# A change to a kernel

A Trainium2 kernel in raw Bass. Each change is traced through the code before it is run; then its result is given, and at the end why.

## The inputs

From the reference program:

~~~python
D_MODEL = 1024
BATCH = 1
SEQ = 2048
DEPTH = 1
MIX_WIDTH = D_MODEL
RET_WIDTH = MIX_WIDTH // 2
CONV_WIDTH = MIX_WIDTH - RET_WIDTH
RET_HEADS = 4
RET_HEAD_DIM = RET_WIDTH // RET_HEADS
CHUNK = 128
CONV_KERNEL = 31
MEM_LEN = 256
XATTN_HEADS = 4
XATTN_HEAD_DIM = D_MODEL // XATTN_HEADS
D_FF = 4 * D_MODEL
ROPE_THETA = 10000.0
EPS = 1e-6
IN_COLS = 4 * RET_WIDTH + 2 * CONV_WIDTH
kernel_name = "hybrid_retention_conformer_xattn_block"
_drawn_inputs = setup_inputs
def setup_inputs(seed: int = 0) -> dict:
    key = jax.random.key(seed)
    ks = jax.random.split(key, 24)
    f32 = jnp.float32
    def nrm(k, shape, scale):
        return jax.random.normal(k, shape, f32) * scale
    def gain(k, shape):
        return 1.0 + 0.05 * jax.random.normal(k, shape, f32)
    g0 = 1.0 - 2.0 ** (-5.0 - np.arange(RET_HEADS, dtype=np.float32))
    base_logit = jnp.asarray(np.log(g0) - np.log1p(-g0), f32)
    return {
        "x": jax.random.normal(ks[0], (BATCH, SEQ, D_MODEL), f32),
        "mem": jax.random.normal(ks[1], (BATCH, MEM_LEN, D_MODEL), f32),
        "positions": jnp.broadcast_to(jnp.arange(SEQ, dtype=jnp.int32), (BATCH, SEQ)),
        "mix_norm_w": gain(ks[2], (DEPTH, D_MODEL)),
        "w_in": nrm(ks[3], (DEPTH, D_MODEL, IN_COLS), D_MODEL ** -0.5),
        "ret_decay_f": base_logit[None] + 0.1 * jax.random.normal(ks[4], (DEPTH, RET_HEADS), f32),
        "ret_decay_b": base_logit[None] + 0.1 * jax.random.normal(ks[5], (DEPTH, RET_HEADS), f32),
        "ret_gn_w": gain(ks[6], (DEPTH, RET_WIDTH)),
        "ret_gn_b": nrm(ks[7], (DEPTH, RET_WIDTH), 0.02),
        "conv_w": nrm(ks[8], (DEPTH, CONV_KERNEL, 1, CONV_WIDTH), CONV_KERNEL ** -0.5),
        "conv_b": nrm(ks[9], (DEPTH, CONV_WIDTH), 0.02),
        "conv_ln_w": gain(ks[10], (DEPTH, CONV_WIDTH)),
        "conv_ln_b": nrm(ks[11], (DEPTH, CONV_WIDTH), 0.02),
        "w_out": nrm(ks[12], (DEPTH, MIX_WIDTH, D_MODEL), MIX_WIDTH ** -0.5),
        "xattn_norm_w": gain(ks[13], (DEPTH, D_MODEL)),
        "mem_norm_w": gain(ks[14], (DEPTH, D_MODEL)),
        "w_xq": nrm(ks[15], (DEPTH, D_MODEL, D_MODEL), D_MODEL ** -0.5),
        "w_xkv": nrm(ks[16], (DEPTH, D_MODEL, 2 * D_MODEL), D_MODEL ** -0.5),
        "w_xo": nrm(ks[17], (DEPTH, D_MODEL, D_MODEL), D_MODEL ** -0.5),
        "mlp_norm_w": gain(ks[18], (DEPTH, D_MODEL)),
        "w_ff1": nrm(ks[19], (DEPTH, D_MODEL, D_FF), D_MODEL ** -0.5),
        "w_ff2": nrm(ks[20], (DEPTH, D_FF, D_MODEL), D_FF ** -0.5),
        "final_norm_w": gain(ks[21], (D_MODEL,)),
    }
def setup_inputs(seed=0):
    import zlib
    import numpy as np
    out = dict(_drawn_inputs(seed))
    spreads = {}
    factors = {'ret_gn_w': 2.829,
     'ret_gn_b': 7.245,
     'conv_b': 3.812,
     'conv_ln_b': 6.903,
     'xattn_norm_w': 8.0,
     'mem_norm_w': 8.0,
     'mlp_norm_w': 6.601}
    for name, (base, spread) in spreads.items():
        noise = np.random.default_rng([zlib.crc32(name.encode()), seed]).standard_normal(out[name].shape)
        drawn = base * np.exp(spread * noise) if base else spread * noise
        out[name] = __import__('jax').numpy.asarray(drawn.astype(out[name].dtype))
    for name, factor in factors.items():
        out[name] = (out[name] * factor).astype(out[name].dtype)
    return out
~~~

## The kernel

This version passes the check below. Parts that the changes do not touch are left out, as marked.

~~~python
from contextlib import ExitStack
import numpy as np
import concourse.bass as bass
from concourse import mybir
F32 = mybir.dt.float32
F32R = mybir.dt.float32r
I32 = mybir.dt.int32
ALU = mybir.AluOpType
ACT = mybir.ActivationFunctionType
AX = mybir.AxisListType
P = 128
ROPE_THETA = 10000.0
# ... lines 13 to 15 left out
def build(nc, x, mem, positions, mix_norm_w, w_in, ret_decay_f, ret_decay_b, ret_gn_w, ret_gn_b,
          conv_w, conv_b, conv_ln_w, conv_ln_b, w_out, xattn_norm_w, mem_norm_w,
          w_xq, w_xkv, w_xo, mlp_norm_w, w_ff1, w_ff2, final_norm_w, rope_freq, out):
    S, D = x.shape[1], x.shape[2]
    M = mem.shape[1]
    KT = D // P
    NC = 512
    NS = S // NC
    HALF = S // 2
    NH = HALF // NC
    R = ret_gn_w.shape[1]
    CW = conv_b.shape[1]
    CT = CW // P
    TAPS = conv_w.shape[1]
    PAD = TAPS // 2
    HEADS = ret_decay_f.shape[1]
    HD = R // HEADS
    CH = S // P
    XH = 4
    XHD = D // XH
    FF = w_ff1.shape[2]
    FG = FF // D
    KSCALE = float(HD) ** -0.5
    XSCALE = float(XHD) ** -0.5
    assert HD == P and CT == HEADS == XH == NS == 4 and KT == 8 and NH == 2 and M == 2 * P and TAPS == 31
# ... lines 41 to 47 stand in the diff
        GP += {"O": 0, "M": 0, "T": 2}.get(item[0], 1)
    SLOT = {"b": 0, "V0": 1, "a": 1, "V1": 0, "q": 0, "O0": 1, "k": 1, "O1": 0, "v": 0, "K0": 1, "Q0": 1, "g": 1, "K1": 0, "Q1": 0}
    NTH = {name: [m for m in SLOT if SLOT[m] == s].index(name) for name, s in SLOT.items()}
    FILLS = 7
    SPLIT = {name: i for i, name in enumerate(m for m in SLOT if m[0] != "Q")}
# ... lines 53 to 67 left out
    conv_d = nc.dram_tensor("conv_d", [CT, P, S], F32).ap()
# ... lines 69 to 73 left out
    with es:
        def sem(name):
            return es.enter_context(nc.semaphore(name))
# ... lines 77 to 82 left out
        taps = alloc(es, "taps", [P, TAPS * CT], F32)
# ... lines 84 to 101 left out
        ps = es.enter_context(nc.psum_tensor("ps", [P, 8, NC], F32))
        with ExitStack() as s1:
# ... lines 104 to 113 left out
            vhl = alloc(s1, "vhl", [P, 2, 2, M], F32R)
            with ExitStack() as over:
                khl = alloc(over, "khl", [P, 2, 2, M], F32R)
# ... lines 117 to 126 left out
            pst = alloc(s1, "pst", [P, 2, 2, NC], F32R)
            st = alloc(s1, "st", [P, NS, NC], F32)
        with ExitStack() as s2:
            def b2(name, shape=(P, S), dt=F32):
                return alloc(s2, name, list(shape), dt)
            qb_, qsb = b2("q_in"), b2("q_sw")
            st_b = b2("st_b", (P, CH, P))
            k_rot_b = b2("k_rot")
            q_rot_b = b2("q_rot")
            k_tok = b2("k_tok", (P, CH, P))
            q_f, q_b = b2("q_f"), b2("q_b")
            v_f, v_b = b2("v_f", (P, CH, P)), b2("v_b", (P, CH, P))
            st_f = b2("st_f", (P, CH, P))
            v_tok = b2("v_tok", (P, CH, P))
            sT = b2("sT", (P, CH, P))
            yn = sT
            y_b = b2("y_b", (P, NS, NC))
            gb = b2("g_in")
            cr = b2("cr", (P, NC))
            xi_f, xi_b = b2("xi_f", (P, HEADS, P)), b2("xi_b", (P, HEADS, P))
# ... lines 147 to 156 stand in the diff
            cvs = (cv_even, cv_odd)
            cv_w = b2("cv_w", (P, 2, NC))
            yv, yr = b2("yv", (P, CH)), b2("yr", (P, CH))
        with ExitStack() as s3:
            def b3(name, shape, dt=F32, stack=s3):
# ... lines 162 to 179 left out
            Y_AT = [0, 1, 2, 4, 3, 7, 6, 5]
            DOWN = (3, 2, 1, 0)
# ... lines 182 to 197 left out
        xt_mm, hi0, xt_free = sem("xt_mm"), sem("hi0"), sem("xt_free")
        pad_ok = sem("pad_ok")
        conv_step, acc_st = sem("conv_step"), sem("acc_st")
        st_st = [sem(f"st_st{n}") for n in range(NS)]
        kv_hi = sem("kv_hi")
# ... lines 203 to 212 stand in the diff
            eng.wait_ge(bank_free, g + 1 + G0)
        def bank_left(eng, c, item, extra=0):
            g = GI[item] + extra
            eng.wait_ge(proj_free[g % 4], PB * c + g // 4 + 1)
        def wait_alone(eng, which, value):
            eng.wait_ge(which, value)
            eng.sem_inc(passed, 1)
# ... lines 220 to 224 left out
        def start_at_one(eng, *semaphores):
            for which in semaphores:
                eng.sem_inc(which, 1)
        block = es.enter_context(nc.Block())
        l_q, l_qs, l_k, l_ks, l_v, l_g = (sem(n) for n in ("l_q", "l_qs", "l_k", "l_ks", "l_v", "l_g"))
        tab_in, tab, tab_sin, tab_st = (sem(n) for n in ("tab_in", "tab", "tab_sin", "tab_st"))
        dec_in, iot, dec_dve, dec_act = (sem(n) for n in ("dec_in", "iot", "dec_dve", "dec_act"))
        l_sin, l_cos, dpos, dlin, zero_st = sem("l_sin"), sem("l_cos"), sem("dpos"), sem("dlin"), sem("zero_st")
        p_qs, p_ks, p_qc, p_kc, p_qf = sem("p_qs"), sem("p_ks"), sem("p_qc"), sem("p_kc"), sem("p_qf")
        r_q, r_k, q_rot, k_rot = sem("r_q"), sem("r_k"), sem("q_rotd"), sem("k_rotd")
# ... lines 235 to 237 left out
        s_mm, s_ev, y_mm, y_sq = sem("s_mm"), sem("s_ev"), sem("y_mm"), sem("y_sq")
# ... lines 239 to 246 left out
        ysp_hi, ysp_lo = sem("ysp_hi"), sem("ysp_lo")
# ... lines 248 to 258 left out
        def _(sp):
# ... lines 260 to 262 left out
            def load_x(n):
                for t in range(4):
                    at = n * NC + t * P
                    sp.dma_start(xt[:, n % 2, t, :], x[0, at:at + P, :]).then_inc(x_in[n % 2][t], 16)
# ... lines 267 to 277 left out
            def conv_store(c):
                wait_alone(sp, conv_step, 1 + TAPS * c + TAPS)
                sp.dma_start(conv_d[c], acc[:, :]).then_inc(acc_st, 16)
            def proj_loads(c):
# ... lines 282 to 292 left out
                rows_of(0, w_xo[0, bass.ds((2 * c + 1) * P, P), :])
# ... lines 294 to 296 left out
                columns(1, w_xkv[0, :, bass.ds(2 * c * P, P)])
                split_of(c, "K0")
                columns(1, w_xq[0, :, bass.ds(2 * c * P, P)])
                split_of(c, "v")
                columns(0, w_xkv[0, :, bass.ds((2 * c + 1) * P, P)])
                sp.wait_ge(mm_done, GP * c + GI["T0"] + 2)
                columns(1, in_cols(c, "g"))
                split_of(c, "K1")
                columns(0, w_xq[0, :, bass.ds((2 * c + 1) * P, P)])
# ... lines 306 to 310 left out
            sp.dma_start(dec[:, 0, :], ret_decay_f[0:1, :].to_broadcast([P, HEADS])).then_inc(dec_in, 16)
            sp.dma_start(dec[:, 1, :], ret_decay_b[0:1, :].to_broadcast([P, HEADS])).then_inc(dec_in, 16)
# ... lines 313 to 317 left out
            with sp.Fori(1, HEADS) as c:
                sp.wait_ge(mm_done, GP * (c - 1) + GI["T1"] + 2)
# ... lines 320 to 322 left out
                conv_store(c - 1)
# ... lines 324 to 327 left out
            def load_ks(h):
                sp.dma_start(ksb[0:H2, :], proj_d[4 + h, H2:P]).then_inc(l_ks, 16)
                sp.dma_start(ksb[H2:P, :], proj_d[4 + h, 0:H2]).then_inc(l_ks, 16)
            def load_v(h):
                sp.dma_start(vb[:, :], proj_d[8 + h]).then_inc(l_v, 16)
            def load_q(h):
                sp.dma_start(qb_[:, :], proj_d[h]).then_inc(l_q, 16)
# ... lines 335 to 347 left out
            for n in range(NS):
                sp.wait_ge(st_st[n], 1 + 16 * 4)
            sp.wait_ge(dec_dve, DEC_LIN)
            load_ks(0)
            sp.wait_ge(tab_st, 1 + 32 * HEADS)
            sp.wait_ge(mm_done, GP * (HEADS - 1) + GI["K1"] + 1)
            sp.dma_start(sin_t[:, :], tab_d[0]).then_inc(l_sin, 16)
# ... lines 355 to 371 stand in the diff
            sp.wait_ge(phase, 5 * 1)
            sp.wait_ge(k_rot, 1)
            load_k(1)
            load_ks(1)
# ... lines 376 to 383 left out
            for h in range(HEADS):
# ... lines 385 to 416 left out
                sp.wait_ge(c_out, CT * (h + 1))
                sp.dma_start(conv_chunk(y_d[HEADS:HEADS + CT], h), cvs[h % 2][:, :, :]).then_inc(c_st, 16)
# ... lines 419 to 470 left out
        def _(pool):
# ... lines 472 to 480 left out
            def split_weights(j, full, slot, used, which=mm_done):
# ... lines 482 to 484 left out
                pool.tensor_scalar(whi[:, slot, :, :], wraw[:, slot, :, :], 1.0, 0.0, ALU.mult, ALU.add).then_inc(w_hi, 1)
                pool.wait_ge(w_hi, j + 1)
                pool.tensor_tensor(wlo[:, slot, :, :], wraw[:, slot, :, :], whi[:, slot, :, :],
                                   ALU.subtract).then_inc(w_ready, 1)
# ... lines 489 to 500 left out
            def proj_splits(c):
# ... lines 502 to 505 left out
                proj_split(c, "k", 1 + 2 * c + 1, o_mm)
                proj_split(c, "O1", done(c, "q3"))
                wait_alone(pool, v_cen, KT * c + KT)
                proj_split(c, "v", 1 + 2 * c + 2, o_mm)
                proj_split(c, "K0", done(c, "k3"))
                proj_split(c, "g", 1 + 2 * c + 1, m_mm)
                proj_split(c, "K1", done(c, "v3"))
            proj_splits(0)
            with pool.Fori(1, HEADS) as c:
                proj_split(c, "b", 1 + 2 * c, m_mm)
                proj_split(c, "V0", done(c - 1, "g3"))
                proj_splits(c)
            leave_phase(pool)
            def swapped_k(h):
                pool.wait_ge(l_ks, 32 * h + 32)
                pool.tensor_tensor(ksb[:, :], ksb[:, :], sin_t[:, :], ALU.mult).then_inc(p_ks, 1)
            def swapped_q(h):
                pool.wait_ge(l_qs, 32 * h + 32)
                pool.tensor_tensor(qsb[:, :], qsb[:, :], sin_t[:, :], ALU.mult).then_inc(p_qs, 1)
            def straight_k(h):
                pool.wait_ge(l_k, 16 * h + 16)
                pool.tensor_tensor(kb_[:, :], kb_[:, :], cos_t[:, :], ALU.mult).then_inc(p_kc, 1)
            def straight_q(h):
                pool.wait_ge(l_q, 16 * h + 16)
                pool.tensor_tensor(qb_[:, :], qb_[:, :], cos_t[:, :], ALU.mult).then_inc(p_qc, 1)
            def decayed_q(h):
                pool.wait_ge(q_rot, h + 1)
# ... lines 533 to 542 stand in the diff
                        pool.wait_ge(l_g, 16 * h + 16)
                    pool.wait_ge(y_aff, 4 * h + j + 1)
                    dst = y_stage[:, Y_AT[HEADS - 1], i, :] if h == HEADS - 1 and i < NH else y_b[:, i, :]
                    pool.tensor_tensor(dst, y_b[:, i, :], gb[:, i * NC:(i + 1) * NC], ALU.mult).then_inc(y_out, 1)
            pool.wait_ge(l_sin, 16)
            swapped_k(0)
            pool.wait_ge(l_cos, 16)
# ... lines 550 to 594 left out
        def _(pe):
# ... lines 596 to 614 left out
            pe.transpose(ps[:, 5, 0:TAPS * CT], trow[0:TAPS * CT, :],
                         ident[0:TAPS * CT, 0:TAPS * CT]).then_inc(vec_mm, 1)
            pe.wait_ge(vec_ok, 2)
            def turn_x(n, at, scaled):
                pe.wait_ge(x_sc, scaled)
                for k in range(KT):
                    if at + k >= 4:
                        pe.wait_ge(xt_free, at + k - 3)
# ... lines 623 to 634 left out
            def projections(c):
# ... lines 636 to 647 left out
                def values_out(r):
                    slot, first, last = SLOT[f"O{r}"], r == 0, r == 1
                    bank_left(pe, c, f"V{r}")
                    pe.wait_ge(w_hi, BP * c + SPLIT[f"O{r}"] + 1)
                    if r == 0:
                        pe.wait_ge(pre_lo, 1 + 8 * c)
# ... lines 654 to 664 left out
                    mm.then_inc(o_mm, 1)
# ... lines 666 to 673 left out
                def keys_in(r):
                    slot, first, last = SLOT[f"Q{r}"], r == 0, r == 1
# ... lines 676 to 678 left out
                    for k in range(KT):
                        if r == 0 and k % 2 == 0:
                            pe.wait_ge(pre_lo, 1 + 8 * c + k // 2 + 1)
# ... lines 682 to 686 left out
                    mm.then_inc(m_mm, 1)
# ... lines 688 to 716 left out
            def token_bank(h, j, first):
                return first + j if h == 0 else j % 2
            def value_tokens(h):
                pe.wait_ge(l_v, 16 * h + 16)
                for j in range(4):
# ... lines 722 to 727 left out
                    for c in range(4):
                        cc = 4 * j + c
                        last = pe.transpose(ps[:, token_bank(h, j, 0), c * P:(c + 1) * P], vb[:, cc * P:(cc + 1) * P], ident[:, :])
# ... lines 731 to 740 left out
            def chunk_states(h):
                pe.wait_ge(v2, 2 * h + 1)
                pe.wait_ge(kt_ev, 4 * h + 4)
                for i in range(4):
                    if h and i == 3:
                        pe.wait_ge(c_mul, CT * h)
# ... lines 747 to 751 left out
                for j, i in enumerate(DOWN):
# ... lines 753 to 758 left out
            def scores_in(h):
                pe.wait_ge(q_rot, h + 1)
                pe.wait_ge(f_scan, 15 * h + 15)
                for i in DOWN:
                    for c in range(4):
                        cc = 4 * i + c
                        last = pe.matmul(ps[:, i, c * P:(c + 1) * P], k_rot_b[:, cc * P:(cc + 1) * P],
                                         q_rot_b[:, cc * P:(cc + 1) * P], start=True, stop=True)
# ... lines 767 to 773 stand in the diff
                    cc = 4 * i + c
                    o = ps[:, 4 + i, c * P:(c + 1) * P]
                    pe.matmul(o, sT[:, cc, :], v_tok[:, cc, :], start=True, stop=False)
                    pe.matmul(o, q_f[:, cc * P:(cc + 1) * P], st_f[:, cc, :], start=False, stop=False)
                    last = pe.matmul(o, q_b[:, cc * P:(cc + 1) * P], st_b[:, cc, :], start=False, stop=True)
                last.then_inc(y_mm, 1)
            def conv_means(h):
                pe.wait_ge(c_in[h % 2], 16 * (h // 2) + 16)
                for c in range(CT):
                    last = pe.matmul(ps[:, 3, :], mean_mat[:, :], cvs[h % 2][:, c, :], start=(c == 0), stop=(c == CT - 1))
                last.then_inc(c_me, 1)
            def conv_vars(h):
                pe.wait_ge(c_cen, CT * h + CT)
                bank = VAR_BANK[h]
                for c in range(CT):
                    pe.wait_ge(c_sq, CT * h + c + 1)
                    pe.matmul(ps[:, bank, :], mean_mat[:, :], squares_of(h, c), start=(c == 0), stop=(c == CT - 1)).then_inc(c_va, 1)
# ... lines 791 to 810 left out
            def first_mix():
# ... lines 812 to 842 left out
                pe.wait_ge(c_mul, CT * HEADS)
# ... lines 844 to 856 left out
            for h in range(2):
# ... lines 858 to 1004 left out
                else:
                    final_tiles(0, 2, 3)
                    bank_ready(G + G_PER_HALF + 1)
                    final_sums(1, 1)
# ... lines 1009 to 1015 stand in the diff
                n = v.shape[1] // P
                act.dma_start(vrow[at:at + n, :], v.rearrange("a (k p) -> (a k) p", p=P)).then_inc(vec_in, 16)
                at += n
            act.dma_start(trow[0:TAPS * CT, :], conv_w.rearrange("a t b (c p) -> (a t b c) p", p=P)).then_inc(vec_in, 16)
            act.wait_ge(consts, 6)
            act.activation(junk[:, 0:1], eps[:, :], ACT.Copy).then_inc(p_exp, 4)
# ... lines 1022 to 1028 left out
            def root(first, last, count):
                act.wait_ge(x_sq, count)
                act.activation(rx[:, first:last], ssx[:, first:last], ACT.Sqrt, bias=eps[:, :], scale=1.0 / D).then_inc(x_rt, 1)
            def high_x(n, at, ahead=None):
                for k in range(KT):
                    act.wait_ge(xt_mm, at + k + 1)
                    act.activation(xhi[:, k, n, :], ps[:, 4 + k % 4, :], ACT.Copy, scale=vec[:, V_MIX + k:V_MIX + k + 1]).then_inc(hi0, 1)
# ... lines 1036 to 1049 left out
            for k in range(KT):
                act.wait_ge(xt_mm, 2 * KT + k + 1)
                act.activation(mhi[:, k, :], ps[:, 4 + k % 4, 0:M], ACT.Copy, scale=vec[:, V_MEM + k:V_MEM + k + 1]).then_inc(hi0, 1)
# ... lines 1053 to 1060 left out
            with act.Fori(0, HEADS) as c:
# ... lines 1062 to 1065 left out
                def store(name, tile, *chunks):
                    for n in chunks:
                        if name == "q":
                            bank_left(act, c, f"a{n}")
                        else:
                            act.wait_ge(st_st[n], 1 + 64 * c + 16 * "qkvg".index(name))
                        src, left = evacuated(name, n)
                        act.activation(st[:, n, :], src, ACT.Silu if name == "g" else ACT.Copy).then_inc(left, 1)
                        bank_left(act, c, f"{name}{n}")
                        act.dma_start(proj_d[tile + c, :, n * NC:(n + 1) * NC], st[:, n, :]).then_inc(st_st[n], 16)
                def decays():
                    for d in range(2):
                        act.activation(zeta[:, d, bass.ds(c, 1)], io_c[:, d:d + 1], ACT.Exp, bias=log_k,
                                       scale=lg[:, 5, d, bass.ds(c, 1)]).then_inc(dec_act, 1)
                    act.activation(gch[:, :, bass.ds(c, 1)], lg[:, 5, :, bass.ds(c, 1)], ACT.Exp, scale=float(P)).then_inc(dec_act, 1)
                    act.activation(dmask[:, bass.ds(c, 1), :], dmask[:, bass.ds(c, 1), :], ACT.Exp, bias=log_k).then_inc(dec_act, 1)
                def centre_values():
                    act.wait_ge(w_full[0], 16 * FILLS * c + 16 * NTH["v"] + 16)
                    for k in range(KT):
                        act.activation(wraw[:, 0, k, :], wraw[:, 0, k, :], ACT.Copy, accum_out=v_mean[:, k:k + 1]).then_inc(v_sum, 1)
                    act.wait_ge(v_sum, (KT + 1) * c + KT)
                    act.activation(v_mean[:, :], v_mean[:, :], ACT.Copy, scale=-1.0 / P).then_inc(v_sum, 1)
# ... lines 1088 to 1090 left out
                def gate(n):
                    act.wait_ge(st_st[n], 1 + 64 * c)
                    src, left = evacuated("b", n)
                    act.activation(st[:, n, :], src, ACT.Sigmoid).then_inc(left, 1)
                def high(name, dst):
                    g = GI[name]
                    act.wait_ge(mm_done, GP * c + g + 1)
                    act.activation(dst, ps[:, g % 4, 0:M], ACT.Copy).then_inc(kv_hi, 1)
                def query_high(r):
                    slot, g = SLOT[f"Q{r}"], GI[f"T{r}"]
                    for half in range(2):
                        act.wait_ge(mm_done, GP * c + g + half + 1)
# ... lines 1103 to 1117 stand in the diff
                    for m in range(first, first + 2):
# ... lines 1119 to 1128 stand in the diff
                act.wait_ge(tab, 9 * c + 9)
                act.activation(ang[:, :], ang[:, :], ACT.Sin).then_inc(tab_sin, 1)
                act.activation(turns[:, :], turns[:, :], ACT.Sin, bias=half_pi[:, :], scale=-1.0).then_inc(tab_sin, 1)
                act.wait_ge(tab_sin, 2 * c + 2)
                act.dma_start(tab_d[0, :, bass.ds(c * NC, NC)], ang[:, :]).then_inc(tab_st, 16)
                act.dma_start(tab_d[1, :, bass.ds(c * NC, NC)], turns[:, :]).then_inc(tab_st, 16)
                high("V1", vhl[:, 1, 0, :])
                store("q", 0, 0, 1, 2, 3)
                store("k", 4, 0)
                centre_values()
                store("k", 4, 1)
                wait_alone(act, o_mm, 1 + 2 * c + 2)
                made(0)
                store("k", 4, 2)
                made(2)
                store("k", 4, 3)
                act.wait_ge(iot, 3)
                act.wait_ge(dec_dve, DEC_LIN)
                decays()
                store("v", 8, 0, 1)
                wait_alone(act, tab_st, 1 + 32 * c + 32)
# ... lines 1150 to 1163 stand in the diff
                    for d, xi in ((0, xi_f), (1, xi_b)):
                        act.activation(xi[:, h, :], io_s[:, d, :], ACT.Exp, scale=lg[:, 5, d, h:h + 1]).then_inc(dec_act, 1)
            def key_evac(h):
                if h:
                    act.wait_ge(kvb_mm, 4 * h)
                for j in range(4):
                    act.wait_ge(kt_mm, 4 * h + j + 1)
                    act.activation(k_tok[:, 4 * j:4 * j + 4, :].rearrange("p c d -> p (c d)"), ps[:, 4 + j if h == 0 else j % 2, :],
                                   ACT.Copy).then_inc(kt_ev, 1)
            def value_evac(h):
                if h:
                    act.wait_ge(y_mm, 4 * h)
                for j in range(4):
                    act.wait_ge(vt_mm, 4 * h + j + 1)
                    act.activation(v_tok[:, 4 * j:4 * j + 4, :].rearrange("p c d -> p (c d)"), ps[:, j if h == 0 else j % 2, :],
                                   ACT.Copy).then_inc(vt_ev, 1)
            def weighted_values(h, d):
# ... lines 1181 to 1183 left out
                act.activation((v_f, v_b)[d][:, :, :], v_tok[:, :, :], ACT.Copy, scale=zeta[:, d, h:h + 1]).then_inc(v2, 1)
            def y_squares(h, j):
# ... lines 1186 to 1188 left out
                act.activation(w1[:, j % 2, :], ps[:, 4 + DOWN[j], :], ACT.Square).then_inc(y_sq, 1)
# ... lines 1190 to 1199 left out
            def conv_squares(h, c):
                act.wait_ge(c_cen, CT * h + c + 1)
                if c >= 2 and h + 1 < HEADS:
                    act.wait_ge(c_va, CT * h + c - 1)
# ... lines 1204 to 1206 left out
            def conv_root(h):
                act.wait_ge(c_va, CT * h + CT)
                act.activation(cr[:, :], ps[:, VAR_BANK[h], :], ACT.Sqrt, bias=eps[:, :], scale=P / CW).then_inc(c_std, 1)
            def conv_gates(h):
                for c in range(CT):
                    w, b = vec[:, V_LNW + c:V_LNW + c + 1], vec[:, V_LNB + c:V_LNB + c + 1]
                    act.wait_ge(c_mul, CT * h + c + 1)
                    act.activation(cvs[h % 2][:, c, :], cvs[h % 2][:, c, :], ACT.Silu, bias=b, scale=w).then_inc(c_out, 1)
            def split_high(h, tiles):
                for k in tiles:
                    if h == 0 and k == HEADS - 1:
                        act.wait_ge(y_out, 4 * (HEADS - 1) + NH)
                    elif k == HEADS - 1:
                        act.wait_ge(y_in[k], 16)
                    else:
                        act.wait_ge(y_in[k], 16 * h + 16)
                    if h == 0:
                        act.wait_ge(s_mm, 4 * HEADS)
                        if k >= HEADS:
                            act.wait_ge(y_mm, 4 * HEADS)
                    act.activation(ahi[:, k, :, :], y_stage[:, Y_AT[k], :, :], ACT.Copy).then_inc(ysp_hi, 1)
            value_evac(0)
            act.wait_ge(dec_act, DEC_EXP)
            weighted_values(0, 0)
            key_evac(0)
            act.wait_ge(iot, 5)
# ... lines 1233 to 1275 left out
            for h in range(2):
                G = G_HALF0 + G_PER_HALF * h
                H = H_PER_HALF * h
                Q = Q_PER_HALF * h
                def residual(i, u, hb, qb, norm, order=S_FIRST, half=None, which=range(4)):
                    for idx in which:
                        s, n = order[idx]
                        e = 4 * i + idx
                        if half is not None:
                            wait_alone(act, xr_mm, 16 * half + e + 1)
                            act.activation(res[:, 2 * i + s, n, :], ps[:, 4 + idx, :], ACT.Copy).then_inc(xr_cp, 1)
                        released(act, u + e)
                        act.activation(bhi[:, 2 * i + s, n, :], res[:, 2 * i + s, n, :], ACT.Copy,
                                       scale=vec[:, bass.ds(norm + 2 * i + s, 1)]).then_inc(hi_done, 1)
# ... lines 1290 to 1314 left out
                def probs_high(U):
                    hh, n = U // 4, U % 4 // 2
                    act.wait_ge(pt_mm, 16 * h + U + 1)
                    act.activation(ahi[:, 2 * hh:2 * hh + 2, n, (U % 2) * M:(U % 2 + 1) * M],
                                   ps[:, 6 + U % 2, :].rearrange("p (m k) -> p m k", m=2), ACT.Copy).then_inc(pt_hi, 1)
# ... lines 1320 to 1328 left out
                def hidden_high(g):
                    with act.Fori(0, KT // 2) as i:
                        for s in range(2):
                            for n in range(NH):
                                e = 4 * i + 2 * s + n
                                act.wait_ge(z_up, 64 * h + 16 * g + e + 1)
                                act.activation(ahi[:, 2 * i + s, n, :], z[:, n, :], ACT.Copy).then_inc(hi_done, 1)
# ... lines 1336 to 1344 left out
                def finished(e, m, n):
# ... lines 1346 to 1348 left out
                    act.activation(zfin[:, m, n, :], res[:, m, n, :], ACT.Copy, scale=vec[:, bass.ds(V_FIN + m, 1)]).then_inc(zf, 1)
# ... lines 1350 to 1352 left out
                def final_rows(n, *tiles):
                    act.wait_ge(n_rc, 6 * h + 4 + n + 1)
                    for t in tiles:
# ... lines 1356 to 1363 left out
                        at = h * HALF + n * NC + t * P
                        act.dma_start(out[0, at:at + P, :], rows[:, t % 2, :]).then_inc(f_st[t % 2], 16)
# ... lines 1366 to 1389 left out
        def _(dve):
# ... lines 1391 to 1397 left out
            dve.tensor_copy(taps[:, :], ps[:, 5, 0:TAPS * CT]).then_inc(vec_ok, 1)
            def scale_x(n, which):
# ... lines 1400 to 1402 left out
                for t in range(4):
                    dve.tensor_scalar(xt[:, n % 2, t, :], xt[:, n % 2, t, :], rx[:, 4 * n + t:4 * n + t + 1], None, ALU.mult).then_inc(x_sc, 1)
            def low_x(n, at):
                for k in range(KT):
                    dve.wait_ge(hi0, at + k + 1)
                    dve.scalar_tensor_tensor(out=xlo[:, k, n, :], in0=ps[:, 4 + k % 4, :], scalar=vec[:, V_MIX + k:V_MIX + k + 1],
                                             in1=xhi[:, k, n, :], op0=ALU.mult, op1=ALU.subtract).then_inc(xt_free, 1)
# ... lines 1410 to 1415 left out
            for t in range(2):
                dve.tensor_scalar(memt[:, t, :], memt[:, t, :], rx[:, 16 + t:17 + t], None, ALU.mult).then_inc(x_sc, 1)
            low_x(1, KT)
            for k in range(KT):
                dve.wait_ge(hi0, 2 * KT + k + 1)
                dve.scalar_tensor_tensor(out=mlo[:, k, :], in0=ps[:, 4 + k % 4, 0:M], scalar=vec[:, V_MEM + k:V_MEM + k + 1],
                                         in1=mhi[:, k, :], op0=ALU.mult, op1=ALU.subtract).then_inc(xt_free, 1)
# ... lines 1423 to 1428 left out
            step(dve.scalar_tensor_tensor(out=lg[:, 0], in0=dec[:, :, :], scalar=-1.0, in1=dec[:, :, :],
                                          op0=ALU.mult, op1=ALU.max), 1)
# ... lines 1431 to 1433 left out
            step(dve.tensor_tensor(lg[:, 4], lg[:, 1], lg[:, 4], ALU.subtract), 4)
            step(dve.reciprocal(lg[:, 5], lg[:, 2]), 5)
            step(dve.tensor_tensor(lg[:, 4], lg[:, 4], lg[:, 5], ALU.mult), 6)
# ... lines 1437 to 1439 left out
            step(dve.tensor_tensor(lg[:, 5], lg[:, 5], lg[:, 4], ALU.subtract), 9)
# ... lines 1441 to 1443 left out
            step(dve.tensor_scalar(io_t[:, 1, :], io_0[:, :], 0.0, -1.0, ALU.min, ALU.mult), 10)
            for h in range(HEADS):
                dve.tensor_scalar(dmask[:, h, :], io_t[:, 0, :], lg[:, 5, 0, h:h + 1], None, ALU.mult).then_inc(dlin, 1)
                dve.wait_ge(dlin, h + 1)
                step(dve.scalar_tensor_tensor(out=dmask[:, h, :], in0=io_t[:, 1, :], scalar=lg[:, 5, 1, h:h + 1],
                                              in1=dmask[:, h, :], op0=ALU.mult, op1=ALU.add), 11 + h)
            dve.wait_ge(pad_ok, 2)
            with dve.Fori(0, HEADS) as c:
                def gated(n):
# ... lines 1453 to 1455 left out
                    dve.tensor_tensor(upad[:, PAD + n * NC:PAD + (n + 1) * NC], ps[:, g % 4, :], st[:, n, :],
                                      ALU.mult).then_inc(proj_free[g % 4], 1)
                def low(name, order, hl):
                    g = GI[name]
                    dve.wait_ge(kv_hi, 4 * c + order + 1)
                    dve.tensor_tensor(hl[:, 1, :], ps[:, g % 4, 0:M], hl[:, 0, :], ALU.subtract).then_inc(proj_free[g % 4], 1)
                def query_low(r):
                    slot, g = SLOT[f"Q{r}"], GI[f"T{r}"]
                    for half in range(2):
                        cut = slice(4 * half, 4 * half + 4)
                        dve.wait_ge(wt_hi, 4 * c + 2 * r + half + 1)
                        dve.tensor_tensor(wlo[:, slot, cut, :].rearrange("p k m -> p (k m)"), ps[:, (g + half) % 4, :],
# ... lines 1468 to 1474 stand in the diff
                    if t == 0:
                        dve.wait_ge(acc_st, 1 + 16 * c)
                        ins = dve.tensor_scalar(acc[:, :], src, taps[:, bass.ds(c, 1)], vec[:, bass.ds(V_CB + c, 1)],
                                                ALU.mult, ALU.add)
                    else:
                        ins = dve.scalar_tensor_tensor(out=acc[:, :], in0=src, scalar=taps[:, bass.ds(CT * t + c, 1)],
                                                       in1=acc[:, :], op0=ALU.mult, op1=ALU.add)
# ... lines 1482 to 1485 left out
                dve.wait_ge(conv_step, 1 + TAPS * c)
                low("V0", 0, vhl[:, 0])
                dve.wait_ge(tab_in, 16 * c + 32)
                turn(0, dve.tensor_copy(ang[:, :], pos_i[:, :]))
                turn(1, dve.tensor_scalar(ang[:, :], ang[:, :], freq[:, 0:1], None, ALU.mult))
                turn(2, dve.tensor_scalar(turns[:, :], ang[:, :], float(1 / (2 * np.pi)), MAGIC, ALU.mult, ALU.add))
                turn(3, dve.tensor_scalar(turns[:, :], turns[:, :], -MAGIC, None, ALU.add))
                for m, part in enumerate(TWO_PI_PARTS):
                    turn(4 + m, dve.scalar_tensor_tensor(out=ang[:, :], in0=turns[:, :], scalar=-part, in1=ang[:, :],
                                                         op0=ALU.mult, op1=ALU.add))
                turn(7, dve.tensor_scalar(ang[:, :], ang[:, :], 3.1415925, -3.1415925, ALU.min, ALU.max))
                turn(8, dve.scalar_tensor_tensor(out=turns[:, :], in0=ang[:, :], scalar=-1.0, in1=ang[:, :],
                                                 op0=ALU.mult, op1=ALU.max))
                gated(0)
                gated(1)
                low("V1", 1, vhl[:, 1])
# ... lines 1502 to 1504 left out
                def taps_of(first, last):
                    for t in range(first, last):
                        tap(t)
                taps_of(0, 16)
                made_low(0)
                made_low(1)
                taps_of(16, 18)
                made_low(2)
                made_low(3)
# ... lines 1514 to 1522 stand in the diff
            leave_phase(dve)
            def rotate_k(h):
                dve.wait_ge(p_kc, h + 1)
                if h == 0:
                    dve.wait_ge(mm_done, G_HALF0)
                else:
# ... lines 1529 to 1549 stand in the diff
                    dve.scalar_tensor_tensor(out=st_f[:, c + 1, :], in0=st_f[:, c, :], scalar=gch[:, 0, h:h + 1],
                                             in1=ps[:, c // 4, (c % 4) * P:(c % 4 + 1) * P],
                                             op0=ALU.mult, op1=ALU.add).then_inc(f_scan, 1)
            def backward_scan(h, j):
                dve.wait_ge(kvb_mm, 4 * h + j + 1)
                for m in range(4 * j, min(4 * j + 4, CH - 1)):
                    c = CH - 1 - m
                    dve.wait_ge(b_scan, 15 * h + m)
                    dve.scalar_tensor_tensor(out=st_b[:, c - 1, :], in0=st_b[:, c, :], scalar=gch[:, 1, h:h + 1],
                                             in1=ps[:, 4 + c // 4, (c % 4) * P:(c % 4 + 1) * P],
                                             op0=ALU.mult, op1=ALU.add).then_inc(b_scan, 1)
            def masked_scores(h, j):
                i = DOWN[j]
                dve.wait_ge(s_mm, 4 * h + j + 1)
                dve.tensor_tensor(sT[:, 4 * i:4 * i + 4, :], ps[:, i, :].rearrange("p (c q) -> p c q", c=4),
                                  dmask[:, h, :].unsqueeze(1).to_broadcast([P, 4, P]), ALU.mult).then_inc(s_ev, 1)
            def square_sums(h, j):
                i = DOWN[j]
                dve.wait_ge(y_sq, 4 * h + j + 1)
                dve.tensor_reduce(yv[:, 4 * i:4 * i + 4], w1[:, j % 2, :].rearrange("p (c e) -> p c e", c=4), AX.X, ALU.add).then_inc(y_red, 1)
            def normalised(h):
# ... lines 1571 to 1573 left out
                for i in TURNS[h]:
                    dve.tensor_tensor(yn[:, 4 * i:4 * i + 4, :], ps[:, 4 + i, :].rearrange("p (c e) -> p c e", c=4),
                                      yr[:, 4 * i:4 * i + 4].unsqueeze(2).to_broadcast([P, 4, P]), ALU.mult).then_inc(y_nrm, 1)
            def conv_centre(h):
                dve.wait_ge(c_me, h + 1)
                for c in range(CT):
                    dve.scalar_tensor_tensor(out=cvs[h % 2][:, c, :], in0=ps[:, 3, :], scalar=-float(P) / CW, in1=cvs[h % 2][:, c, :],
                                             op0=ALU.mult, op1=ALU.add).then_inc(c_cen, 1)
# ... lines 1582 to 1584 left out
            def conv_norm(h):
                dve.wait_ge(c_rc, h + 1)
                for c in range(CT):
                    dve.tensor_tensor(cvs[h % 2][:, c, :], cvs[h % 2][:, c, :], ps[:, VAR_BANK[h], :], ALU.mult).then_inc(c_mul, 1)
            def split_low(h, tiles):
                for k in tiles:
                    dve.wait_ge(ysp_hi, KT * h + Y_ORDER.index(k) + 1)
                    dve.tensor_tensor(alo[:, k, :, :], y_stage[:, Y_AT[k], :, :], ahi[:, k, :, :], ALU.subtract).then_inc(ysp_lo, 1)
# ... lines 1593 to 1604 stand in the diff
                square_sums(h, 0)
                if last:
                    conv_centre(h)
                    split_low(0, [0, 1])
                    square_sums(h, 1)
# ... lines 1610 to 1618 left out
                else:
                    rotate_q(h + 1)
# ... lines 1621 to 1628 left out
            for h in range(2):
                G = G_HALF0 + G_PER_HALF * h
                H = H_PER_HALF * h
                Q = Q_PER_HALF * h
                def residual(i, g, hb, qb, norm, order=S_FIRST, half=None, which=range(4)):
                    for idx in which:
# ... lines 1635 to 1642 left out
                        dve.scalar_tensor_tensor(out=blo[:, m, n, :], in0=res[:, m, n, :], scalar=vec[:, bass.ds(norm + m, 1)],
                                                 in1=bhi[:, m, n, :], op0=ALU.mult, op1=ALU.subtract).then_inc(lo_done, 1)
# ... lines 1645 to 1669 left out
                dve.tensor_scalar(rtx[:, :], rt[:, :], XSCALE, None, ALU.mult).then_inc(tok_rc, 1)
                dve.tensor_scalar(nrt[:, :], rt[:, :], -XSCALE, None, ALU.mult).then_inc(tok_rc, 1)
                zero_sums(1)
                dve.wait_ge(tok_rc, 2 * h + 2)
                def row_max(U):
# ... lines 1675 to 1678 left out
                    dve.tensor_tensor(nb[:, c], mx[:, c], nrt[:, c], ALU.mult).then_inc(nb_done, 1)
                def normalise(U):
# ... lines 1681 to 1684 left out
                    for t in range(2):
                        dve.tensor_scalar(pr[:, U % 2, t, :], pr[:, U % 2, t, :], ri[:, 2 * u + t:2 * u + t + 1], None,
                                          ALU.mult).then_inc(p_nrm, 1)
                def probs_low(U):
# ... lines 1689 to 1691 left out
                    dve.tensor_tensor(alo[:, 2 * hh:2 * hh + 2, n, cols], ps[:, 6 + U % 2, :].rearrange("p (m k) -> p m k", m=2),
                                      ahi[:, 2 * hh:2 * hh + 2, n, cols], ALU.subtract).then_inc(pt_lo, 1)
# ... lines 1694 to 1705 left out
                def hidden(g):
                    with dve.Fori(0, KT // 2) as i:
                        for s in range(2):
                            for n in range(NH):
# ... lines 1710 to 1712 left out
                                dve.tensor_tensor(z[:, n, :], ps[:, 2 * s + n, :], rstd[:, n, :], ALU.mult).then_inc(bank_free, 1)
                                released(dve, gg)
                                dve.scalar_tensor_tensor(out=z[:, n, :], in0=z[:, n, :], scalar=0.0, in1=z[:, n, :],
                                                         op0=ALU.max, op1=ALU.mult).then_inc(z_up, 1)
                                dve.wait_ge(hi_done, H + H_FF + 16 * g + e + 1)
                                dve.tensor_tensor(alo[:, 2 * i + s, n, :], z[:, n, :], ahi[:, 2 * i + s, n, :],
                                                  ALU.subtract).then_inc(lo_done, 1)
# ... lines 1720 to 1739 left out
                def final_rows(n, *tiles):
                    for t in tiles:
# ... lines 1742 to 1745 left out
                        dve.tensor_scalar(rows[:, t % 2, NC:D], ps[:, 4 + 2 * (t % 2) + 1, :], rt[:, 4 * n + t:4 * n + t + 1], None,
                                          ALU.mult).then_inc(f_cd, 1)
# ... lines 1748 to 1793 left out
~~~

## The check

Each version is built for the chip and then run in the instruction-level simulator with its race detector on. The run must end, and the outputs must be finite and agree with the reference within bounds. A version can fail by a data race, a semaphore race, a deadlock, NaN or inf, wrong values, a read of memory that it has not written, or a refusal by the build. The simulator fills memory that was never written with NaN and refuses most reads of bytes that still belong to an earlier tile.

## Change 1, to the kernel above

~~~diff
--- before.py
+++ after.py
@@ -41,7 +41,7 @@
     COL = {"q": 0, "k": 4, "v": 8, "g": 12, "a": 16, "b": 20}
     ORDER = ["b0", "b1", "V0", "b2", "b3", "a0", "a1", "V1", "a2", "a3", "q0", "q1", "O0", "q2", "q3",
              "k0", "k1", "O1", "k2", "k3", "v0", "v1", "K0", "T0", "v2", "M0", "v3",
-             "g0", "g1", "K1", "T1", "g2", "M1", "g3"]
+             "g0", "K1", "g1", "T1", "g2", "M1", "g3"]
     GI, GP = {}, 0
     for item in ORDER:
         GI[item] = GP
@@ -147,10 +147,10 @@
             io_s = b2("io_s", (P, 2, P))
             b2("room", (P, 2, P))
             cos_t, sin_t = b2("cos_t"), b2("sin_t")
-            vb = b2("v_in")
+            cv_even = b2("cv_even", (P, CT, NC))
             kb_ = b2("k_in")
             b2("pad_room", (P, 2 * PAD + 2))
-            cv_even, ksb = b2("cv_even", (P, CT, NC)), b2("k_sw")
+            vb, ksb = b2("v_in"), b2("k_sw")
             b2("mask_room", (P, HEADS, P))
             w1 = b2("w1", (P, 2, NC))
             cv_odd = b2("cv_odd", (P, CT, NC))
@@ -203,10 +203,15 @@
         wt_hi, o_mm, m_mm = sem("wt_hi"), sem("o_mm"), sem("m_mm")
         pre_hi, pre_lo = sem("pre_hi"), sem("pre_lo")
         pre_st = [sem("pre_st0"), sem("pre_st1")]
+        pre_v, pre_k = sem("pre_v"), sem("pre_k")
         G0 = 4
         VAR_BANK = (3,) * (HEADS - 1) + (7,)
         def squares_of(h, c):
             return w1[:, c - 2, :] if h + 1 == HEADS and c >= 2 else cv_w[:, c % 2, :]
+        def made_in(m):
+            if m < 6:
+                return pst[:, m % 2, :, :]
+            return (vhl, khl)[m - 6][:, :, :, :].rearrange("p r a m -> p r (a m)")
         DEC_LIN = 10 + HEADS
         DEC_EXP = 2 + 4 * HEADS
         def released(eng, g):
@@ -355,17 +360,16 @@
             sp.dma_start(cos_t[:, :], tab_d[1]).then_inc(l_cos, 16)
             sp.wait_ge(conv_step, 1 + TAPS * HEADS)
             load_k(0)
-            sp.wait_ge(m_mm, 1 + 2 * HEADS)
+            conv_store(HEADS - 1)
+            sp.wait_ge(acc_st, 1 + 16 * HEADS)
             load_v(0)
-            for s in range(2):
-                sp.wait_ge(pre_st[s], 1 + 16 * (4 * HEADS - 1))
             sp.wait_ge(mm_done, G_HALF0)
             load_q(0)
-            conv_store(HEADS - 1)
-            sp.wait_ge(acc_st, 1 + 16 * HEADS)
+            sp.wait_ge(pre_v, 1 + 16 * HEADS)
+            sp.wait_ge(pre_k, 1 + 16 * HEADS)
             load_conv(0)
             for s in range(2):
-                sp.wait_ge(pre_st[s], 1 + 16 * 4 * HEADS)
+                sp.wait_ge(pre_st[s], 1 + 16 * 3 * HEADS)
             for n in range(NS):
                 sp.wait_ge(st_st[n], 1 + 16 * 4 * HEADS)
             leave_phase(sp)
@@ -533,10 +537,12 @@
                 pool.wait_ge(dec_act, DEC_EXP + 2 * h + 2)
                 if h:
                     pool.wait_ge(y_mm, 4 * h)
-                for dst, xi in ((q_f, xi_f), (q_b, xi_b)):
-                    pool.tensor_tensor(dst[:, :].rearrange("p (c q) -> p c q", q=P),
-                                       q_rot_b[:, :].rearrange("p (c q) -> p c q", q=P),
-                                       xi[:, bass.ds(h, 1), :].to_broadcast([P, CH, P]), ALU.mult).then_inc(p_qf, 1)
+                for i in DOWN:
+                    for dst, xi in ((q_f, xi_f), (q_b, xi_b)):
+                        at = slice(i * NC, (i + 1) * NC)
+                        pool.tensor_tensor(dst[:, at].rearrange("p (c q) -> p c q", q=P),
+                                           q_rot_b[:, at].rearrange("p (c q) -> p c q", q=P),
+                                           xi[:, bass.ds(h, 1), :].to_broadcast([P, 4, P]), ALU.mult).then_inc(p_qf, 1)
             def gated(h):
                 for j, i in enumerate(TURNS[h]):
                     if j == 0:
@@ -767,7 +773,7 @@
                     last.then_inc(s_mm, 1)
             def retained(h, j):
                 i = DOWN[j]
-                pe.wait_ge(p_qf, 2 * h + 2)
+                pe.wait_ge(p_qf, 8 * h + 2 * j + 2)
                 pe.wait_ge(s_ev, 4 * h + j + 1)
                 pe.wait_ge(b_scan, 15 * h + min(4 * j + 4, 15))
                 for c in range(4):
@@ -1009,7 +1015,7 @@
                     final_tiles(1, 0, 1, 2, 3)
         @block.scalar
         def _(act):
-            start_at_one(act, tab_st, acc_st, o_mm, m_mm, *pre_st, *st_st)
+            start_at_one(act, tab_st, acc_st, o_mm, m_mm, pre_v, pre_k, *pre_st, *st_st)
             at = 0
             for v in (mix_norm_w, mem_norm_w, xattn_norm_w, mlp_norm_w, final_norm_w.rearrange("(a n) -> a n", a=1),
                       conv_b, conv_ln_w, conv_ln_b, ret_gn_w, ret_gn_b):
@@ -1103,15 +1109,16 @@
                         act.activation(whi[:, slot, 4 * half:4 * half + 4, :].rearrange("p k m -> p (k m)"),
                                        ps[:, (g + half) % 4, :], ACT.Copy).then_inc(wt_hi, 1)
                 def made_high(m):
-                    act.wait_ge(pre_st[m % 2], 1 + 64 * c + 16 * (m // 2))
-                    act.activation(pst[:, m % 2, 0, :], ps[:, 4 + m % 4, :], ACT.Copy).then_inc(pre_hi, 1)
+                    if m < 6:
+                        act.wait_ge(pre_st[m % 2], 1 + 48 * c + 16 * (m // 2))
+                    act.activation(made_in(m)[:, 0, :], ps[:, 4 + m % 4, :], ACT.Copy).then_inc(pre_hi, 1)
                 def made_store(m):
                     act.wait_ge(pre_lo, 1 + 8 * c + m + 1)
                     if m < 4:
                         dst = vwo_d[:, 2 * c + m // 2, :, (m % 2) * NC:(m % 2 + 1) * NC].rearrange("a p n -> p a n")
                     else:
                         dst = wqk_d[c, :, :, 2 * (m - 4):2 * (m - 4) + 2, :].rearrange("a p k m -> p a (k m)")
-                    act.dma_start(dst, pst[:, m % 2, :, :].bitcast(F32)).then_inc(pre_st[m % 2], 16)
+                    act.dma_start(dst, made_in(m).bitcast(F32)).then_inc(pre_st[m % 2] if m < 6 else pre_v if m == 6 else pre_k, 16)
                 def made(first):
                     for m in range(first, first + 2):
                         made_high(m)
@@ -1119,10 +1126,12 @@
                         made_store(m)
                 act.wait_ge(tab_st, 1 + 32 * c)
                 wait_alone(act, m_mm, 1 + 2 * c)
+                wait_alone(act, pre_k, 1 + 16 * c)
                 act.dma_start(pos_i[:, :], positions[0:1, bass.ds(c * NC, NC)].to_broadcast([P, NC])).then_inc(tab_in, 16)
                 gate(0)
                 gate(1)
                 wait_alone(act, o_mm, 1 + 2 * c)
+                wait_alone(act, pre_v, 1 + 16 * c)
                 high("V0", vhl[:, 0, 0, :])
                 gate(2)
                 gate(3)
@@ -1150,14 +1159,15 @@
                 high("K0", khl[:, 0, 0, :])
                 query_high(0)
                 store("v", 8, 2, 3)
-                store("g", 12, 0, 1)
+                store("g", 12, 0)
                 high("K1", khl[:, 1, 0, :])
+                store("g", 12, 1)
                 query_high(1)
                 store("g", 12, 2)
                 wait_alone(act, m_mm, 1 + 2 * c + 2)
                 made(4)
+                made(6)
                 store("g", 12, 3)
-                made(6)
             leave_phase(act)
             def query_decays(*heads):
                 for h in heads:
@@ -1468,7 +1478,7 @@
                                           whi[:, slot, cut, :].rearrange("p k m -> p (k m)"), ALU.subtract).then_inc(proj_free[(g + half) % 4], 1)
                 def made_low(m):
                     dve.wait_ge(pre_hi, 8 * c + m + 1)
-                    dve.tensor_tensor(pst[:, m % 2, 1, :], ps[:, 4 + m % 4, :], pst[:, m % 2, 0, :], ALU.subtract).then_inc(pre_lo, 1)
+                    dve.tensor_tensor(made_in(m)[:, 1, :], ps[:, 4 + m % 4, :], made_in(m)[:, 0, :], ALU.subtract).then_inc(pre_lo, 1)
                 def tap(t):
                     src = upad[:, t:t + S]
                     dve.wait_ge(conv_step, 1 + TAPS * c + t)
@@ -1514,9 +1524,11 @@
                 taps_of(18, 21)
                 low("K0", 2, khl[:, 0])
                 query_low(0)
-                taps_of(21, TAPS)
+                taps_of(21, 28)
                 low("K1", 3, khl[:, 1])
+                taps_of(28, 30)
                 query_low(1)
+                taps_of(30, TAPS)
                 for m in range(4, 8):
                     made_low(m)
             dve.sem_inc(bank_free, G_HALF0 + G0)
@@ -1529,21 +1541,22 @@
                     dve.wait_ge(s_mm, 4 * h)
                 dve.wait_ge(p_ks, h + 1)
                 dve.tensor_tensor(k_rot_b[:, :], kb_[:, :], ksb[:, :], ALU.add).then_inc(k_rot, 1)
+            def straight_q0():
+                dve.wait_ge(l_q, 16)
+                dve.wait_ge(l_cos, 16)
+                dve.tensor_tensor(qb_[:, :], qb_[:, :], cos_t[:, :], ALU.mult).then_inc(r_q, 1)
             def rotate_q(h):
                 if h == 0:
-                    dve.wait_ge(l_q, 16)
-                    dve.wait_ge(l_cos, 16)
-                    dve.tensor_tensor(qb_[:, :], qb_[:, :], cos_t[:, :], ALU.mult).then_inc(r_q, 1)
                     dve.wait_ge(r_q, 1)
                 else:
                     dve.wait_ge(p_qc, h)
-                    dve.wait_ge(p_qf, 2 * h)
+                    dve.wait_ge(p_qf, 8 * h)
                 dve.wait_ge(p_qs, h + 1)
                 dve.tensor_tensor(q_rot_b[:, :], qb_[:, :], qsb[:, :], ALU.add).then_inc(q_rot, 1)
-            def forward_scan(h):
+            def forward_scan(h, first=0, last=CH - 1):
                 if h:
                     dve.wait_ge(y_mm, 4 * h)
-                for c in range(CH - 1):
+                for c in range(first, last):
                     if c % 4 == 0:
                         dve.wait_ge(kvf_mm, 4 * h + c // 4 + 1)
                     dve.wait_ge(f_scan, 15 * h + c)
@@ -1593,12 +1606,17 @@
             rotate_k(0)
             dve.memset(st_f[:, 0, :], 0.0).then_inc(zero_st, 1)
             dve.memset(st_b[:, CH - 1, :], 0.0).then_inc(zero_st, 1)
-            rotate_q(0)
+            straight_q0()
             dve.wait_ge(dec_act, DEC_EXP)
             dve.wait_ge(zero_st, 2)
             for h in range(HEADS):
                 last = h + 1 == HEADS
-                forward_scan(h)
+                if h == 0:
+                    forward_scan(0, 0, 8)
+                    rotate_q(0)
+                    forward_scan(0, 8)
+                else:
+                    forward_scan(h)
                 for j in range(4):
                     backward_scan(h, j)
                     masked_scores(h, j)
~~~

### Trace

1. The hunks in order.
 - `ORDER`: K1 moves ahead of g1, which changes `GI` for K1 and g1 and their PSUM banks.
 - s2 allocation: `cv_even` and `vb` exchange places.
 - `pre_v`, `pre_k` and `made_in(m)` are added: m=6 uses `vhl`, m=7 uses `khl`.
 - SP tail: `conv_store(3)` and its `acc_st` wait come before `load_v(0)`; the `m_mm` and `pre_st` waits become `pre_v`/`pre_k` and a count of 3*HEADS.
 - Pool `decayed_q`: eight pieces per head; `retained` and `rotate_q` waits on `p_qf` rescaled.
 - ACT: two more initial values of one, made_high/made_store through `made_in`, two `wait_alone`, g0/K1/g1 order, `made(6)` before g3.
 - DVE: `made_low`, tap positions, `straight_q0`, split `forward_scan`, later `rotate_q(0)`.

2. Indices. O and M count 0, T counts 2. K0=20, T0=21,22, v2=23, v3=24, g0=25, now K1=26 and g1=27, T1=28,29, g2=30, g3=31, GP=32. Only banks 2 and 3 swap: K1 in bank 2, g1 in bank 3. Bank 2 is freed by 22 (DVE `query_low`), 26 (DVE `low`), 30 (ACT). Bank 3 is freed by 23, 27, 31, all ACT. Each remains the (g//4+1)th free of its bank, so `bank_left` for g1, `PB * c + 6 + 1`, is right.

3. Is there a cycle in the new order? PE K1 needs bank 2, freed by `query_low(0)`, and the pool split of K1, which waits for `done(c, "v3")`, earlier on PE. ACT stores g0, then `high("K1")`, then g1, which matches PE's order. T1 needs banks 0 and 1, held by v3 and g0, both evacuated before. Its weights are filled after `split_of(c, "K1")`, which does not need g1. DVE `low("K1")` needs only `kv_hi` 4c+4. `query_low(1)` after tap 29 waits for ACT `query_high(1)`, which waits for nothing later on DVE. No cycle.

4. SP loads `sin_t` after `GI["K1"] + 1`, now one projection earlier. Space: the s2 tensors before `cos_t` are fifteen of 8 KiB plus 2+2+2+1+1, 128 KiB, the size of `xhi` plus `xlo` (8*2048*4 each). `cos_t`, `sin_t` then match `mhi`, `mlo` at 8 KiB each, whose last use would be K1. The s1 order itself is left out; what is visible agrees with the wait naming K1, and that wait still names it.

5. `made_in` shapes. `vhl` is [P,2,2,256]; grouping the last two dimensions gives [P,2,512], contiguous, as `pst[:, m % 2]` was. `[:, 0, :]` is 512 elements against one bank of 512. The DMA destination for m=6 is `wqk_d[c, :, :, 4:6, :]`, [P,2,2*256]. F32R stays and `bitcast(F32)` keeps size. Legal.

6. Is `vhl` free at `made_high(6)`? Its last PE readers are O0 and O1; ACT passed `wait_alone(act, o_mm, 1 + 2 * c + 2)` before `made(0)`. `khl`: M1 is last, and ACT passes `m_mm` 1+2c+2 before `made(4)`. `made_low` writes the second half after `pre_hi`; the DMA is issued after `pre_lo` 1+8c+m+1.

7. Next trip. `high("V0")` is preceded by `wait_alone(act, pre_v, 1 + 16 * c)`: c=0 gives 1 (initial), c=1 gives 17, c=3 gives 49. One store per trip, so each value means complete. Could the tables share bytes with `khl`, since it lives in the `over` stack and ACT waits for `tab_st` before `high("K0")`? If so, `pos_i` must not be loaded over the m=7 store; the `pre_k` wait stands ahead of that DMA, and DVE's table work waits for `tab_in`. Closed.

8. `pre_st`: m=0..5 gives three stores per parity and trip. `1 + 48 * c + 16 * (m // 2)`: c=0,m=4 gives 33, after m=0,2; c=3,m=0 gives 145 = 1+16*9. The final 1+16*12=193 is exact. One increment is in flight per slot at a time, so an intermediate count cannot pass a wait.

9. `made(6)` before g3: ACT waits for DVE `made_low(4..7)`, which follow tap 30. DVE needs nothing of g3. PE's next b-projection in bank 3 waits for the g3 evacuation, which ACT reaches. `made_high(7)` touches bank 7 while DVE may be in 6: separate banks, so no collision of the kind the Trainium skill's PSUM page describes.

10. SP tail and the swap. `kb_` plus `pad_room` is 2080 words, and `upad` spans 2048+32, so what follows is plausibly `acc`. `vb` now lies there, and `load_v(0)` follows `conv_step` 125 and `acc_st` 65: the store has read `acc`. `cv_even` takes 8 KiB where old `vb` waited for `m_mm`, the size of `vhl`+`khl`. `load_conv(0)` waits for `mm_done` G_HALF0, `pre_v` 65 and `pre_k` 65. The dropped `m_mm` wait is implied, because the m=7 store follows ACT's own `m_mm` wait. DRAM: `load_v(0)` reads `proj_d[8]`, covered by `st_st` 65; `load_conv` reads `conv_d` after `acc_st` 65.

11. Does `load_q(0)` lose a guard? It waits for `mm_done` G_HALF0, the last g3. The Trainium skill's tensor-engine page states that matmuls complete in program order, so M1 is finished too. `value_tokens(0)` can start earlier than before; its bank waits are in left-out lines. The old `load_v` guard could not have protected bank 3 either, since `m_mm` 9 did not include g3's evacuation.

12. Does phase three lay tensors over the swapped pair? The s3 allocations and SP's prefetch waits in the head loop are left out. Old `vb` died at the last value transposes; its bytes now belong to `cv_even`, whose last use is the head-2 output store. This place depends on unseen waits. No printed line shows a conflict.

13. `decayed_q`: per j, two increments in `DOWN` order, eight per head. `retained(h, j)` waits for 8h+2j+2: h=0,j=0 gives 2 (both of i=3); h=1,j=2 gives 14; h=3,j=3 gives 32, the total. It reads columns of i=DOWN[j] only. `rotate_q(h)` waits for 8h before rewriting `q_rot_b`. Before overwriting `q_f`, the pool waits for `y_mm` 4h. The broadcast `[P, 4, P]` fits 512 columns.

14. `forward_scan(0, 0, 8)`, `rotate_q(0)`, `forward_scan(0, 8)`: c=0..7 wait for `kvf_mm` 1 and 2, c=8 for 3, c=14 for `f_scan` 14. Could kvf depend on `q_rot`? `chunk_states` waits for `v2` and `kt_ev`; `scores_in` waits for `q_rot` but also for `f_scan` 15, so it comes after all chunk states. `rotate_q(0)` waits for `r_q` 1 from `straight_q0`, which keeps the same-engine read guarded as the VectorE page demands, and for `p_qs`. `q_rot_b` was protected by `rotate_k(0)`'s wait for G_HALF0 on the same engine.

15. Taps: 21..27, 28..29, 30; all 31 once, in order, so `conv_step` ends at 1+31(c+1).

16. Weighing: no fault appears in printed lines. The riskiest new access is the reuse of `vhl`/`khl` as store staging, closed by the `pre_v` and `pre_k` waits before their next writers. The residual doubt is step 12, which would be a data race if an unseen prefetch assumed old `vb`'s lifetime. The forecast is that the version passes.

Verdict before the run: it passes the check (chance of passing: 70 in 100).

### Result

The version failed with a data race.

~~~text
RaceCondition: Single-core race (core 0)
WRITE(ahi) without proper synchronization with prior op READ(q_rot) which is Pool instruction #168, but this WRITE is only synchronized with Pool instructions through #162.
Prior Instruction I-1018 :  PL TensorTensor out=[dt.float32@q_b_set:[[2048, 128], [1, 512]]] in=[dt.float32@q_rot_set:[[2048, 128], [1, 512]], dt.float32@xi_b_set+384:[[512, 128], [0, 4], [1, 128]]] op=AluOpType.mult  update:S[p_qf]++1
Current Instruction I-10624 : ACT Activation wait:S[s_mm]>=16 out=[dt.float32r@ahi_set:[[8192, 128], [1, 1024]]] in=[dt.float32@y_stage_set:[[8192, 128], [1, 1024]], 0, 1, 0] func=ActivationFunctionType.Copy  update:S[ysp_hi]++1
~~~

## Why change 1 failed

Another version passed the same check. Against the failing version:

~~~diff
--- before.py
+++ after.py
@@ -1232,6 +1232,7 @@
                         act.wait_ge(y_in[k], 16 * h + 16)
                     if h == 0:
                         act.wait_ge(s_mm, 4 * HEADS)
+                        act.wait_ge(p_qf, 8 * HEADS)
                         if k >= HEADS:
                             act.wait_ge(y_mm, 4 * HEADS)
                     act.activation(ahi[:, k, :, :], y_stage[:, Y_AT[k], :, :], ACT.Copy).then_inc(ysp_hi, 1)
~~~

The message names Pool's last piece of `decayed_q(3)` (`xi_b_set+384`, `q_b_set` at offset 0) reading `q_rot`, and the ACT write of `ahi` from `y_stage` at offset 0, which is k=0 in `split_high(0, ...)`. The two share SBUF bytes.

That write waits for `s_mm` 16. This covers only PE's reads: `scores_in(3)` needs `q_rot` 4, nothing from Pool's pieces of head 3. The `y_mm` 16 wait applies only to `k >= HEADS`.

In the passing kernel `retained(3, 0)` waited for `p_qf` 8, the end of both whole-head multiplies. ACT's earlier head-3 work on `y_mm` therefore likely brought Pool's order along. Now `retained(h, j)` waits for `8 * h + 2 * j + 2`: 26 for h=3, j=0, two of eight pieces. If #168 is the eighth, #162 is the second, exactly the limit in the message.

The added `act.wait_ge(p_qf, 8 * HEADS)` waits for 32, all pieces. It restores the order and is a cure. Pool's wait for these pieces does not depend on `split_high`, so it adds no cycle.

The deciding rule is in the message and agrees with the Trainium skill's overview: engines run independently, and unsynchronised access to the same memory is a real hazard. On a chip ACT could overwrite `q_rot` before Pool reads it, giving a wrong `q_b`; not run.

The trace in hindsight. Step 13 went wrong. It checked that `retained` reads only its own columns, that `rotate_q(h)` waits for `8 * h`, and that `q_f` is guarded by `y_mm`. It assumed that `rotate_q` is the only later writer of `q_rot_b`'s bytes. After head 3 there is no `rotate_q`; the next owner is a third-phase tensor.

The printed `split_high` shows it: `act.wait_ge(s_mm, 4 * HEADS)` before an SBUF write to `ahi` suggests that `ahi` reuses what `scores_in` reads, `k_rot_b` or `q_rot_b`. No wait there names `p_qf`. Comparing the old `2 * h + 2` with the new count for j=0 shows that y_mm 13 no longer implies the end of Pool's reads.

Step 12 asked about third-phase reuse only for the swapped pair, and step 16 ranked the `vhl`/`khl` staging as riskiest. Step 16 was also wrong that no fault appears in the printed lines and that only the doubt of step 12 remained: the waits of `split_high` and the weakened `p_qf` wait are both printed. The doubt in step 12 is no fault: the passing version keeps that swap. The semaphore counts in steps 8 and 13 are right.

To carry over. When one wait for a whole job is split into waits for its pieces, look for every later writer of the job's input bytes, tensors of the next phase included, that relied on the old first wait to mean that all reads were finished.
